# A change to a kernel

A Trainium2 kernel in raw Bass. Each change is traced through the code before it is run; then its result is given, and at the end why.

## The inputs

From the reference program:

~~~python
D_MODEL = 1024
BATCH = 1
SEQ = 1024
DEPTH = 1
ATTN_HEADS = 16
ATTN_KV_HEADS = 4
ATTN_HEAD_DIM = 64
ATTN_GROUPS = ATTN_HEADS // ATTN_KV_HEADS
ATTN_WIDTH = ATTN_HEADS * ATTN_HEAD_DIM
ATTN_KV_WIDTH = ATTN_KV_HEADS * ATTN_HEAD_DIM
WINDOW = 128
ATTN_BLOCK = 128
MLSTM_HEADS = 8
MLSTM_QK_DIM = 64
MLSTM_V_DIM = 128
MLSTM_QK_WIDTH = MLSTM_HEADS * MLSTM_QK_DIM
MLSTM_V_WIDTH = MLSTM_HEADS * MLSTM_V_DIM
MLSTM_CHUNK = 64
CONV_WIDTH = 4
FORGET_BIAS_LO = 3.0
FORGET_BIAS_HI = 6.0
M_INIT = -1e30
RMS_EPS = 1e-6
SPLIT_SIZES = (ATTN_WIDTH, ATTN_KV_WIDTH, ATTN_KV_WIDTH, ATTN_WIDTH,
               MLSTM_QK_WIDTH, MLSTM_QK_WIDTH, MLSTM_V_WIDTH, MLSTM_HEADS, MLSTM_HEADS,
               MLSTM_V_WIDTH, MLSTM_V_WIDTH, D_MODEL, D_MODEL)
SPLIT_IDX = tuple(sum(SPLIT_SIZES[:i + 1]) for i in range(len(SPLIT_SIZES) - 1))
PROJ_WIDTH = sum(SPLIT_SIZES)
F_GATE_OFFSET = sum(SPLIT_SIZES[:8])
kernel_name = 'hybrid_swa_sink_mlstm_gated_merge'
def setup_inputs(seed: int = 0) -> dict:
    key = jax.random.key(seed)
    ks = jax.random.split(key, 12)
    nrm = jax.random.normal
    x = nrm(ks[0], (BATCH, SEQ, D_MODEL), jnp.float32)
    norm_w = 1.0 + 0.02 * nrm(ks[1], (DEPTH, D_MODEL), jnp.float32)
    w_in = nrm(ks[2], (DEPTH, D_MODEL, PROJ_WIDTH), jnp.float32) * (D_MODEL ** -0.5)
    b_in = 0.01 * nrm(ks[3], (DEPTH, PROJ_WIDTH), jnp.float32)
    b_in = b_in.at[:, F_GATE_OFFSET:F_GATE_OFFSET + MLSTM_HEADS].add(
        jnp.linspace(FORGET_BIAS_LO, FORGET_BIAS_HI, MLSTM_HEADS, dtype=jnp.float32))
    attn_sinks = 0.5 * nrm(ks[4], (DEPTH, ATTN_HEADS), jnp.float32)
    conv_w = nrm(ks[5], (DEPTH, CONV_WIDTH, 2 * MLSTM_QK_WIDTH), jnp.float32) * (CONV_WIDTH ** -0.5)
    conv_b = 0.01 * nrm(ks[6], (DEPTH, 2 * MLSTM_QK_WIDTH), jnp.float32)
    mlstm_norm_w = 1.0 + 0.02 * nrm(ks[7], (DEPTH, MLSTM_V_WIDTH), jnp.float32)
    w_branch_attn = nrm(ks[8], (DEPTH, ATTN_WIDTH, D_MODEL), jnp.float32) * (ATTN_WIDTH ** -0.5)
    w_branch_mlstm = nrm(ks[9], (DEPTH, MLSTM_V_WIDTH, D_MODEL), jnp.float32) * (MLSTM_V_WIDTH ** -0.5)
    w_out = nrm(ks[10], (DEPTH, D_MODEL, D_MODEL), jnp.float32) * (D_MODEL ** -0.5)
    final_norm_w = 1.0 + 0.02 * nrm(ks[11], (D_MODEL,), jnp.float32)
    return {'x': x, 'norm_w': norm_w, 'w_in': w_in, 'b_in': b_in, 'attn_sinks': attn_sinks,
            'conv_w': conv_w, 'conv_b': conv_b, 'mlstm_norm_w': mlstm_norm_w,
            'w_branch_attn': w_branch_attn, 'w_branch_mlstm': w_branch_mlstm,
            'w_out': w_out, 'final_norm_w': final_norm_w}
def setup_inputs(seed=0):
    import zlib
    import numpy as np
    out = dict(_drawn_inputs(seed))
    spreads = {}
    factors = {'norm_w': 6.757,
     'attn_sinks': 200.0,
     'conv_b': 64.0,
     'mlstm_norm_w': 110.849,
     'final_norm_w': 22.621}
    for name, (base, spread) in spreads.items():
        noise = np.random.default_rng([zlib.crc32(name.encode()), seed]).standard_normal(out[name].shape)
        drawn = base * np.exp(spread * noise) if base else spread * noise
        out[name] = __import__('jax').numpy.asarray(drawn.astype(out[name].dtype))
    for name, factor in factors.items():
        out[name] = (out[name] * factor).astype(out[name].dtype)
    return out
~~~

## The kernel

This version passes the check below. Parts that the changes do not touch are left out, as marked.

~~~python
import concourse.bass as bass
from concourse import mybir
from contextlib import ExitStack
F32 = mybir.dt.float32
F32R = mybir.dt.float32r
BF16 = mybir.dt.bfloat16
I8 = mybir.dt.int8
ALU = mybir.AluOpType
ACT = mybir.ActivationFunctionType
AXX = mybir.AxisListType.X
ds = bass.ds
P = 128
D = 1024
T = 1024
KT = D // P
NB = T // P
HEADS, KV, HD = 16, 4, 64
GR = HEADS // KV
MH, MK, MV = 8, 64, 128
PAIRS = MH // 2
EPS = 1e-6
NEG = -1e30
BANK = 512
KB = 1024
Q0, K0, V0, Z0 = 0, 1024, 1280, 1536
MQ0, MK0, MV0, MI0, MF0, MO0, MZ0, GA0, GM0 = 2560, 3072, 3584, 4608, 4616, 4624, 5648, 6672, 7696
R_Q, R_K, R_V, R_Z, R_MQ, R_MK, R_MV, R_O, R_MZ, R_GA, R_GM = 0, 8, 10, 12, 20, 24, 28, 36, 44, 52, 60
R_NORM, R_MNORM, R_CONVW, R_CONVB, ROWS = 68, 76, 84, 116, 124
STD_TILES, BM, BO = 5, 5, 13
GATES = 1
TERMS = 3
MMS = 2 * KT * TERMS
KH = KT // 2
PRODUCT = KH * TERMS
PAIR = 7 * PRODUCT
# ... lines 36 to 41 stand in the diff
EARLY = 3
LEAD, TAIL = 12, 20
def slot(t):
    return t % 2
def landed(t):
    return 16 * (t // 2 + 1) + (16 if t >= GATES and slot(t) == slot(GATES) else 0)
def until(eng, sem, value):
    if isinstance(value, int) and value <= 0:
        return
# ... lines 51 to 56 stand in the diff
        body(i)
    body(count - 1)
def final(i, count):
    return isinstance(i, int) and i == count - 1
def attention_at(n, half):
    if n == NB + 2:
        return 3 * PAIR - 6
    return LEAD + (3 * PAIR - LEAD - TAIL) * (2 * n + half) // (2 * NB + 2)
def chunk_at(pairs, c, half):
    each = (pairs * PAIR - PAIR - 24 - 56) // (2 * NB)
    return PAIR + 24 + each * 15 * (2 * c + half) // 16
def chunks_end(pairs):
    return PAIR + 24 + (pairs * PAIR - PAIR - 24 - 56) // (2 * NB) * 2 * NB
def build(nc, x, norm_w, w_in, b_in, sinks, conv_w, conv_b, mnorm_w, wba, wbm, w_out, fnorm_w, out):
    ctx = ExitStack()
    with ctx:
        def sem(name):
            return ctx.enter_context(nc.semaphore(name))
        BASE = 16512
        H_AT = BASE
        W_AT = H_AT + 112 * KB
        EV_AT = W_AT + 34 * KB
# ... lines 79 to 92 left out
        h11, s2, h12, s3 = h_block("h11", 0), h_block("s2", 1), h_block("h12", 2), h_block("s3", 3)
        h22, s1, s4 = h_block("h22", 4), h_block("s1", 5), h_block("s4", 6)
        h21 = s4
# ... lines 96 to 105 left out
        BLOCKS = (h11, s2, h12, s3, h22, s1, s4)
# ... lines 107 to 135 left out
        ev = at("ev", EV_AT, [P, 2, T])
# ... lines 137 to 185 left out
        decay_tab = sb("decay_tab", [P, PAIRS, NB])
# ... lines 187 to 208 left out
        us_hi = sb("us_hi", [P, BANK], F32R)
# ... lines 210 to 229 left out
        scr_uh = nc.dram_tensor("u_sum_high_scratch", [KH, P, BANK], F32).ap()
# ... lines 231 to 233 left out
        scr_g = nc.dram_tensor("gm_scratch", [KT, P, T], F32).ap()
# ... lines 235 to 253 left out
        s_hi = sem("s_hi")
# ... lines 255 to 290 left out
        p7_done = sem("p7_done")
# ... lines 292 to 295 left out
        c12_out = sem("c12_out")
# ... lines 297 to 342 left out
        gm_out = sem("gm_out")
# ... lines 344 to 346 left out
        u_in = [sem(f"u_in{n}") for n in range(7)]
        u_hi = sem("u_hi")
        u_split = sem("u_split")
# ... lines 350 to 373 left out
        def token_half(h):
            return slice(h * BANK, (h + 1) * BANK)
        def q_part(j, h):
            return q_T[:, j, token_half(h)]
        def z_dest(j, h):
            return silu_z[:, j, token_half(h)]
        def ev_part(j, h):
            return ev[:, j, token_half(h)]
        def y_part(o, j, h, half=True):
            part = slice(2 * h, 2 * h + 2) if half else slice(0, 4)
            if o == 0:
                return ev[:, j, :].rearrange("p (a n) -> p a n", a=4)[:, part, :]
            return merged[:, 4 * j + part.start:4 * j + part.stop, 2 * P * (o - 1):2 * P * o]
        def x_part(o, j, h):
            rows = x_more[:, j, :] if o else x_early[:] if j else ev[:, 0, :]
# ... lines 389 to 399 left out
        def mz_dest(j, h):
            return mz[:, j, token_half(h)]
        def a_part(a):
            return lambda j, h: merged[:, ROWS_OF[a][j], token_half(h)]
# ... lines 404 to 438 left out
        def _(sp):
# ... lines 440 to 510 left out
            def mlstm_weights(p):
# ... lines 512 to 520 left out
                for j in range(2):
                    sp.dma_start(ev[:, j, :], scr_u[ds(p + KH * j, 1)].rearrange("a p n -> p (a n)")).then_inc(us_in, 16)
                pair_weights(i + 3, GM0 + 2 * P * p, GM0 + P + 2 * P * p)
                if not final(p, PAIRS):
                    pair_weights(i + 4, MQ0 + P + P * p, MK0 + P + P * p)
            ended(sp, PAIRS, mlstm_weights)
            def branch_weights(a):
                n, (n1, n2) = WPAIRS + a, ROWS_OF[a]
                first, second = slice(n1 * P, (n1 + 1) * P), slice(n2 * P, (n2 + 1) * P)
                def lower_left():
                    sp.wait_ge(sum_made, 4 * n)
                    sp.wait_ge(w2_ready, n)
                    sp.dma_start(w21[:], wba_cols[:, KH:KT, first]).then_inc(w21_in, 16)
                sp.wait_ge(w1_ready, n)
                sp.dma_start(w11[:], wba_cols[:, 0:KH, first]).then_inc(w11_in, 16)
                if a != 1:
                    lower_left()
                if a == 0:
                    sp.wait_ge(p1_done, WPAIRS)
                    tokens_block(0)
                sp.wait_ge(w7_ready, n)
                sp.dma_start(w12[:], wba_cols[:, 0:KH, second]).then_inc(w12_in, 16)
                if a == 1:
# ... lines 544 to 549 stand in the diff
                    src = scr_u[KH * rows:KH * rows + KH, :, token_half(half)]
                else:
# ... lines 552 to 560 stand in the diff
            for n, done in ((1, p6_done), (2, p2_done), (3, p7_done), (4, p4_done), (5, p5_done), (6, p3_done)):
                sp.wait_ge(done, WPAIRS)
                tokens_block(n)
            for a in range(1, BPAIRS):
                branch_weights(a)
            def second_branch_weights(t):
                sp.dma_start(w_raw[slot(t)][:], wbm_cols[:, :, (t - BM) * P:(t - BM + 1) * P]).then_inc(w_in_sem[slot(t)], 16)
            def u_block(n):
                sp.dma_start(UM_f[:, n, 1], scr_m[2 * n:2 * n + 2].rearrange("a p n -> p a n")).then_inc(u_in[n], 16)
            sp.wait_ge(mu_out, 16 * PAIRS)
            sp.wait_ge(w3_ready, SPAIRS)
            second_branch_weights(BM)
            for n, done in enumerate((p1_done, p6_done, p2_done, p7_done)):
                sp.wait_ge(done, SPAIRS)
                u_block(n)
            second_branch_weights(BM + 1)
            def weights(t0, tiles):
                cols = [c if isinstance(c, int) else sp.snap(c) for _, _, c in tiles]
                need = [n if isinstance(n, int) else sp.snap(n) for n in (t0 + j - 1 for j, _, _ in tiles)]
                for (j, src, _), c, n in zip(tiles, cols, need):
# ... lines 581 to 603 left out
            sp.dma_start(ev[:, 0, :], x_rows[:, 0, :]).then_inc(x_in[0], 16)
# ... lines 605 to 636 left out
            sp.wait_ge(gm_out, 16 * PAIRS)
        @block.gpsimd
        def _(pool):
# ... lines 640 to 704 left out
            def low_3(i):
                pool.wait_ge(w3_hi, i + 1)
                low(w22, ring4).then_inc(w3_ready, 1)
# ... lines 708 to 727 left out
                low_6(i)
                fourth_sum(i)
            pool.wait_ge(w1_hi, 1)
            low(w11, ring0).then_inc(w1_ready, 1)
            pool.wait_ge(tile_done, 4)
            sums(0)
            def lows_of_pair(i):
                low_2(i)
                low_7(i)
                low_3(i)
                low_4(i)
                low_5(i)
            def weights_of_pair(i, hook=None):
                lows_of_pair(i)
                sums(i + 1, hook)
            def first_branch_pair(i):
                first_sum(i)
                second_sum(i)
                third_sum()
# ... lines 747 to 755 stand in the diff
                second_sum(i)
                low_6(i)
                third_sum()
                low_2(i)
                fourth_sum(i)
                low_7(i)
                low_3(i)
                low_4(i)
                low_5(i)
            def last_branch_sums():
                pool.wait_ge(us_in, 32 * PAIRS)
                a11, a21, a12, a22 = [ev[:, j, token_half(h)] for j in range(2) for h in range(2)]
                nc.gpsimd.tensor_tensor(a22, a21, a22, ALU.add)
                nc.gpsimd.tensor_tensor(a21, a11, a21, ALU.subtract)
                pool.drain()
                nc.gpsimd.tensor_tensor(a11, a22, a11, ALU.subtract)
                pool.drain()
                nc.gpsimd.tensor_tensor(a12, a12, a11, ALU.subtract).then_inc(us_made, 1)
            weights_of_pair(0)
            with pool.Fori(1, WPAIRS - 3) as i:
                weights_of_pair(i)
            weights_of_pair(WPAIRS - 3, hook=last_branch_sums)
            weights_of_pair(WPAIRS - 2)
            lows_of_pair(WPAIRS - 1)
            first_branch_pair(WPAIRS)
            second_branch_pair(WPAIRS + 1)
            for i in range(WPAIRS + 2, SPAIRS):
                sums(i)
                lows_of_pair(i)
            for j in range(2):
# ... lines 786 to 788 left out
                if j == 1:
                    pool.wait_ge(u_hi, 6 + UM_POOL + 1)
                    pool.wait_ge(u_split, 6 + 2)
                    nc.gpsimd.tensor_tensor(um_part(UM_POOL)[1], um_full(UM_POOL), um_part(UM_POOL)[0].bitcast(F32),
                                            ALU.subtract).then_inc(um_3_ready, 1)
                    pool.wait_ge(u_split, 6 + KT - 1)
# ... lines 795 to 849 left out
        def _(pe):
# ... lines 851 to 926 left out
            def turn_attention_v(n):
                pe.wait_ge(tile_out, 4 + n)
                for c in range(NB):
                    mm = nc.tensor.transpose(ps[:, X[2 * n + c // 4], (c % 4) * P:(c % 4 + 1) * P],
                                             ev[:, n, c * P:(c + 1) * P], ident[:])
# ... lines 932 to 958 left out
            def product_2(i, lo, hi, third):
                if lo == 0:
                    pe.wait_ge(w2_ready, i + 1)
                    until(pe, c12_out, i)
# ... lines 963 to 965 left out
            def product_7(i, lo, hi, third):
# ... lines 967 to 972 left out
                mm = terms(product_bank(3, third), ring3, s3, lo, hi)
# ... lines 974 to 989 left out
            def product_3(i, lo, hi, third):
# ... lines 991 to 993 left out
                mm = terms(product_bank(6, third), ring4, s4, lo, hi)
# ... lines 995 to 1024 left out
            def attention_step(g):
# ... lines 1026 to 1038 left out
                for n in range(NB + 3):
                    more(attention_at(n, 0))
                    m = n - 3
                    if n < NB:
                        if n == 0:
                            pe.wait_ge(k_in, 32 * (g + 1))
                            pe.wait_ge(c11_out, i0)
                            pe.wait_ge(c12_out, i0)
# ... lines 1047 to 1091 left out
            def mlstm_step(p):
                i0 = 13 + 5 * p
                last = final(p, PAIRS)
# ... lines 1095 to 1099 left out
                def turn_v(j):
                    for c in range(NB):
                        mm = nc.tensor.transpose(ps[:, X[2 * j + c // 4], (c % 4) * P:(c % 4 + 1) * P],
                                                 ev[:, j, c * P:(c + 1) * P], ident[:])
# ... lines 1104 to 1114 left out
                pe.wait_ge(c12_out, i0 + 1)
# ... lines 1116 to 1156 left out
                        more(chunk_at(count, c + 1, 0))
                more(chunks_end(count))
                if not last:
                    more(count * PAIR - 14)
                    turn_h(p)
                more(count * PAIR)
            def turn_h(p):
                pe.wait_ge(m_h, p + 1)
                for j in range(2):
                    for c in range(NB):
                        mm = nc.tensor.transpose(ps[:, X[2 * j + c // 4], (c % 4) * P:(c % 4 + 1) * P],
                                                 v1[:, c, j, 0:MV], ident[:])
                mm.then_inc(m_h_turned, 1)
            ended(pe, PAIRS, mlstm_step)
            def first_branch_pair(i):
                def part(bank, weights, tokens, first=False, last=False):
                    for k in range(KH):
                        mm = nc.tensor.matmul(ps[:, bank, :], weights[:, k, :], tokens[:, k, :], start=first and k == 0,
                                              stop=last and k == KH - 1)
# ... lines 1176 to 1190 stand in the diff
                in_parts(0, ring0, w1_ready).then_inc(p1_done, 1)
                pe.wait_ge(w6_hi, i + 1)
                pe.wait_ge(c22_out, i)
                in_parts(1, ring1, w6_ready).then_inc(p6_done, 1)
                pe.wait_ge(w2_hi, i + 1)
                pe.wait_ge(c12_out, i)
                in_parts(2, ring2, w2_ready).then_inc(p2_done, 1)
                pe.wait_ge(w7_hi, i + 1)
                pe.wait_ge(c_out, i)
                in_parts(3, ring3, w7_ready).then_inc(p7_done, 1)
                pe.wait_ge(w4_hi, i + 1)
                pe.wait_ge(a_copied, i + 1)
                in_parts(4, ring0, w4_ready).then_inc(p4_done, 1)
                pe.wait_ge(w5_hi, i + 1)
                pe.wait_ge(b_out, i + 1)
                in_parts(5, ring1, w5_ready).then_inc(p5_done, 1)
                pe.wait_ge(w3_hi, i + 1)
                pe.wait_ge(c11_out, i + 1)
                in_parts(6, ring4, w3_ready).then_inc(p3_done, 1)
            for a in range(BPAIRS):
                if a == 0:
                    first_branch_pair(WPAIRS)
                elif a == 1:
                    pairs(WPAIRS + 1, 0, 3 * PRODUCT)
                    turn_h(PAIRS - 1)
                    pairs(WPAIRS + 1, 3 * PRODUCT, PAIR)
                else:
                    pairs(WPAIRS + a, 0, PAIR)
            def branch(t, s, part, first=None, freed=False, highs=None):
                pe.wait_ge(w_split, t + 1)
                pe.wait_ge(tile_out, t - 1)
                for m in range(MMS):
# ... lines 1223 to 1243 left out
                    mm = nc.tensor.matmul(ps[:, 2 * s + b, :], w[:, k, :], part(k)[(0, 1, 0)[term]][:, token_half(b)],
# ... lines 1245 to 1248 left out
            def um_landed(k):
                if k == UM_POOL:
                    pe.wait_ge(um_3_ready, 1)
                else:
                    pe.wait_ge(u_split, 6 + (k + 1 if k < UM_POOL else k))
            def um_high(k):
                pe.wait_ge(u_hi, 6 + k + 1)
            def branch_m_step(i):
# ... lines 1257 to 1259 left out
                if not later(i):
                    pe.wait_ge(c12_out, SPAIRS)
                branch(BM + 1 + 2 * i, 0, um_part, None, final(i, KT // 2))
            ended(pe, KT // 2, branch_m_step)
            def output_pair(o):
# ... lines 1265 to 1273 left out
                if o >= 2:
                    pe.wait_ge(c12_out, i - 1)
# ... lines 1276 to 1312 left out
        def _(act):
            A = nc.scalar.activation
            def squares_of(t):
                act.wait_ge(x_in[t], 16)
                act.drain()
                A(ev[:, 0, :], xs[:, t, :], ACT.Square, accum_out=sumsq[:, t:t + 1]).then_inc(x_sumsq, 1)
# ... lines 1319 to 1321 left out
            def high_parts(half):
                for k in range(KT):
                    act.wait_ge(x_turned, KT * half + k + 1)
                    A(H[half][k // KH][0][:, k % KH, :], ps[:, BANKS[half][k], :], ACT.Copy,
# ... lines 1326 to 1339 left out
            A(par[:], ps[:, X[3], 0:ROWS], ACT.Copy).then_inc(act_made, 1)
            root(3)
            act.wait_ge(w_in_sem[0], 16)
            A(w_hi[0][:], w_raw[0][:], ACT.Copy).then_inc(first_w_hi, 1)
# ... lines 1344 to 1353 left out
            def high(ring_slot, raw_or_sum):
                return A(ring_slot[0][:], raw_or_sum[:], ACT.Copy)
# ... lines 1356 to 1383 left out
            def keep_a(i, part, third):
                act.wait_ge(p1_done, i + 1)
                A(part, ps[:, product_bank(0, third), :], ACT.Copy).then_inc(a_copied, 1)
            def k_tile(n, t):
                act.wait_ge(tile_done, t + 1)
                A(ev[:, n, :], dense_ps(t), ACT.Identity, bias=par[:, R_K + n:R_K + n + 1]).then_inc(tile_out, 1)
                act.drain()
                act.dma_start(scr_k[2 * n:2 * n + 2].rearrange("a b n -> (a b) n"), ev[:, n, :]).then_inc(k_out[n], 16)
            def v_tile(n):
                act.wait_ge(tile_done, 4 + n)
                act.wait_ge(k_out[n], 16)
                A(ev[:, n, :], dense_ps(3 + n), ACT.Identity, bias=par[:, R_V + n:R_V + n + 1]).then_inc(tile_out, 1)
# ... lines 1396 to 1401 left out
            A(s1[0][:], s1_f[:], ACT.Copy).then_inc(s_hi, 1)
            act.wait_ge(s_made, 2)
            A(s3[0][:], s3_f[:], ACT.Copy).then_inc(s_hi, 1)
            act.wait_ge(s_made, 3)
            A(s2[0][:], s2_f[:], ACT.Copy).then_inc(s_hi, 1)
# ... lines 1407 to 1433 left out
            def gate_tables():
                act.wait_ge(v_turned, 3)
                A(gate_T[:].rearrange("p g h c -> p (g h c)"), ps[:, X[0], 0:2 * P], ACT.Copy).then_inc(act_made, 1)
# ... lines 1437 to 1455 left out
            A(s4[0][:], s4_sum[:], ACT.Copy).then_inc(s_hi, 1)
# ... lines 1457 to 1465 left out
            def attention_step(g):
# ... lines 1467 to 1482 left out
                def after_next(q):
                    if q == 0:
                        act.drain()
                        act.wait_ge(c12_out, i0 + 2)
                        act.dma_start(scr_a[ds(2 * g, 2)].rearrange("a p n -> p a n"), ev[:]).then_inc(ga_out, 16)
# ... lines 1488 to 1501 left out
                def tanh_z(m):
                    j, h = m % 2, m // 2
                    if m < 2:
                        if m == 0:
                            act.drain()
                            act.wait_ge(c12_out, i0 + 1)
# ... lines 1508 to 1511 left out
                for n in range(NB + 3):
                    retire(attention_at(n, 0))
                    if 3 <= n < EARLY + 3:
# ... lines 1515 to 1518 left out
                        A(by_half(u_early[:, :, m * P:(m + 1) * P]), pv_both, ACT.Copy).then_inc(attn_copied, 1)
                    if n < NB:
# ... lines 1521 to 1524 left out
                        A(pr[:], both_blocks[:, :, 1, :], ACT.Copy).then_inc(cur_copied, 1)
                    if 1 <= n <= NB:
                        earlier = probs[(n - 1) % 2]
                        act.wait_ge(inverse_ready, NB * g + n)
                        for h in range(GR):
                            ins = A(earlier[:, h, :], earlier[:, h, :], ACT.Copy, scale=row_inv[:, h:h + 1])
# ... lines 1531 to 1544 left out
                    if n == (7 if final(g, KV) else 9):
                        act.wait_ge(u_half, g + 1)
                        act.dma_start(scr_u[ds(2 * g, 2)].rearrange("a p n -> p a n")[:, :, token_half(0)],
                                      silu_z[:, :, token_half(0)]).then_inc(u_half_out, 16)
# ... lines 1549 to 1552 left out
                act.dma_start(scr_u[ds(2 * g, 2)].rearrange("a p n -> p a n")[:, :, token_half(1)],
                              silu_z[:, :, token_half(1)]).then_inc(u_out, 16)
# ... lines 1555 to 1563 left out
            def mlstm_step(p):
                i0 = 13 + 5 * p
                last = final(p, PAIRS)
# ... lines 1567 to 1571 left out
                def after_v(q):
                    if q == 0:
                        if later(p):
                            act.wait_ge(gm_out, 16 * p)
                        else:
                            act.wait_ge(ga_out, 16 * KV)
                    after(q, i0, ev_part(0, 0))
                def after_mz(q):
                    if q == 0:
                        if later(p):
                            act.wait_ge(mu_out, 16 * p)
                        else:
                            act.wait_ge(scores_done, NB * KV)
                    after(q, i0 + 1, mz_dest(0, 0))
                def after_o(q):
                    if q == 0:
                        act.wait_ge(m_conv, 2 * (p + 1))
                    after(q, i0 + 2, raw_part(0, 0))
                def after_gm(q):
                    if q == 0:
                        act.drain()
                        act.wait_ge(c12_out, i0 + 3)
                        for j in range(2):
                            A(raw[:, j, 3:], raw[:, j, 3:], ACT.Tanh, scale=0.5).then_inc(o_tanh, 1)
# ... lines 1596 to 1602 stand in the diff
                        store_gm(p)
                        act.wait_ge(mz_used, 6 * (p + 1))
                    after(q, i0 + 4, raw_part(0, 0))
                def retire(position):
                    for q in range(done[0], position // PRODUCT):
                        if q < 7:
                            after_v(q)
                        elif q < 14:
                            after_mz(q - 7)
                        elif q < 21:
                            after_o(q - 14)
                        elif q < 28:
                            after_gm(q - 21)
                        else:
                            after_next(q - 28)
                    done[0] = max(done[0], position // PRODUCT)
                def tanh_z(m):
                    j, h = m % 2, m // 2
                    if m == 0:
                        act.drain()
                        act.wait_ge(c12_out, i0 + 2)
# ... lines 1624 to 1636 left out
                act.wait_ge(c12_out, i0)
                first_tap(1, mk_T)
                for gate in range(4):
                    A(tok_gate[:, :, gate, :], gate_T[:, gate, ds(2 * p, 2), :].rearrange("p h c -> p c h"), ACT.Copy,
                      scale=0.5 * MK ** -0.5 if gate == 1 else 1.0)
                A(pair_decay[:], decay_tab[:, ds(p, 1), :].rearrange("p a c -> p (a c)"), ACT.Copy)
                A(pair_norm[:], par[:, ds(R_MNORM + 2 * p, 2)], ACT.Copy, scale=0.25)
# ... lines 1644 to 1652 left out
                def place_v(j):
                    act.wait_ge(m_v_turned, 2 * p + j + 1)
                    for b in range(2):
                        ins = A(v1[:, 4 * b:4 * b + 4, j, 0:MV],
                                ps[:, X[2 * j + b], :].rearrange("p (c n) -> p c n", n=P), ACT.Copy)
                    ins.then_inc(m_v_ready, 1)
                retire(PAIR + PRODUCT)
                act.wait_ge(m_qk, 2 * p + 2)
                place_v(0)
                def sum_squares(c):
                    act.drain()
                    act.wait_ge(m_den, 8 * p + c + 1)
                    for j in range(2):
                        if j:
                            act.drain()
                        ins = A(junk[:], v1[:, c, j, 0:MV], ACT.Square, scale=den_inv[:, c, j:j + 1],
                                accum_out=sumsq[:, 2 * c + j:2 * c + j + 1])
                    return ins
                for c in range(NB + 1):
                    retire(chunk_at(count, c, 0))
# ... lines 1673 to 1679 stand in the diff
                        act.dma_start(scr_uh[ds(p, 1)].rearrange("a p n -> p (a n)"), us_hi[:].bitcast(F32)).then_inc(us_out, 16)
                        act.dma_start(scr_us[:, :, ds(p, 1)].rearrange("j h a p n -> p (j h) (a n)"),
                                      ev[:].rearrange("p j (h n) -> p (j h) n", h=2)).then_inc(us_out, 16)
                    if c == 0:
                        place_v(1)
                    if c > 1:
                        m = c - 1
                        act.wait_ge(m_prod, 8 * p + c)
                        act.wait_ge(m_state, 8 * p + m)
                        for j in range(2):
                            ins = A(inter[:, j, :], inter_ps(slice(0, P), j), ACT.Copy, scale=tok_gate[:, m, 1, j:j + 1])
                        ins.then_inc(m_inter, 1)
                    if c < NB:
                        if c == 0:
                            act.wait_ge(c_masked, p + 1)
                        if c == 1:
                            act.wait_ge(m_prod, 8 * p + 1)
                        for j in range(2):
                            ins = A(dmat[:, j, :], c_rows[j][:, c * P:(c + 1) * P], ACT.Exp, bias=tok_gate[:, c, 0, j:j + 1])
# ... lines 1699 to 1718 left out
            def store_gm(p):
                act.drain()
                act.wait_ge(c12_out, 13 + 5 * p + 4)
                act.dma_start(scr_g[ds(2 * p, 2)].rearrange("a p n -> p a n"), ev[:]).then_inc(gm_out, 16)
            def block_high(n):
                act.wait_ge(u_in[n], 16)
                A(BLOCKS[n][0][:], u_raw[n][:], ACT.Copy).then_inc(u_hi, 1)
            ended(act, PAIRS, mlstm_step)
            act.wait_ge(ga_out, 16 * KV)
            def gate_row(j, stored, k):
                act.dma_start(ev[:, j, :], stored[ds(k, 1)].rearrange("a p n -> p (a n)")).then_inc(gate_in[j], 16)
            def gate_tanh_of(j, n):
                act.wait_ge(gate_in[j], 16 * n)
                A(ev[:, j, :], ev[:, j, :], ACT.Tanh, scale=0.5).then_inc(gate_tanh, 1)
            def first_high(t):
                s = slot(t)
                act.wait_ge(w_in_sem[s], landed(t))
                A(w_hi[s][:], w_raw[s][:], ACT.Copy).then_inc(first_w_hi, 1)
            for a in range(BPAIRS):
                i, last = WPAIRS + a, a == BPAIRS - 1
                for q in range(7):
                    if q == 0 and a == 0:
                        act.wait_ge(m_prod, NB * PAIRS)
                    if q == 0 and a == 1:
                        act.wait_ge(mz_used, 6 * PAIRS)
                    if q == 0 and a == 3:
                        act.wait_ge(m_h_turned, PAIRS)
                    after(q, i, a_part(a)(0, 0), last)
# ... lines 1747 to 1753 stand in the diff
                            act.wait_ge(gm_out, 16 * PAIRS)
                        else:
                            act.wait_ge(a_gated, 2 * a)
                        for j in range(2):
                            gate_row(j, scr_a, ROWS_OF[a][j])
                    if q == 1 and a == 2:
                        act.wait_ge(mu_ready, PAIRS)
                        act.dma_start(scr_m[KT - 2:KT].rearrange("a p n -> p a n"), mz[:]).then_inc(mu_out, 16)
                    if q == 4 and last:
                        act.wait_ge(w6_ready, SPAIRS)
# ... lines 1764 to 1770 stand in the diff
                            gate_row(j, scr_a, ROWS_OF[a][j])
                    if q == 6:
                        if last:
                            act.wait_ge(p3_done, SPAIRS)
                            first_high(BM + 1)
                        for j in range(2):
                            gate_tanh_of(j, a + 1)
            def output_high(hi, f):
                A(hi[:], f[:], ACT.Copy).then_inc(wo_hi_ready, 1)
            for n in range(KT):
                i, j = divmod(n, 2)
                if n < 2:
                    act.wait_ge(a_gated, KT - 1 + n)
                else:
                    act.wait_ge(merged_ready, n - 1)
                gate_row(j, scr_g, n)
                if n >= 1:
                    gate_tanh_of((n - 1) % 2, KT // 2 + (n - 1) // 2 + 1)
                if n == 1:
                    act.wait_ge(mu_out, 16 * PAIRS)
# ... lines 1791 to 1815 left out
            def o_high(n, src):
                return A(o_ring[n][0][:], src, ACT.Copy)
# ... lines 1818 to 1831 left out
            def first_high_2(part):
                A(o_ring[2][0][:, part, :], merged_part(1, 0, 0)[:, part, :], ACT.Copy).then_inc(w2_hi, 1)
# ... lines 1834 to 1857 left out
            def again_high(n, block):
                act.wait_ge(wo_again[n + 2], 16)
                A(block[0][:], f_again[n][:], ACT.Copy).then_inc(wo_hi_ready, 1)
# ... lines 1861 to 1872 left out
            def o_head(o):
# ... lines 1874 to 1876 left out
                A(y_part(o, 1, 0), o_bank(O_BANKS[o % 2][0]), ACT.Copy, scale=0.5).then_inc(a_copied, 1)
                o_high_4(o)
            o_head(0)
            for o in range(OPAIRS):
# ... lines 1881 to 1917 left out
                if not last:
                    square(o, c12_out, 1, 0)
                else:
# ... lines 1921 to 1923 left out
                    A(c21, c21, ACT.Copy, scale=rstd[:, 0:1]).then_inc(res_root, 1)
                    for a in range(2):
                        act.wait_ge(c12_out, SPAIRS + OPAIRS + a)
# ... lines 1927 to 1934 left out
            A(last_half, last_half, ACT.Copy, scale=rstd[:, 1:2]).then_inc(res_root, 1)
# ... lines 1936 to 1938 left out
        def _(dve):
# ... lines 1940 to 1987 left out
            def low_part(s, full, n):
                dve.wait_ge(s_hi, n)
# ... lines 1990 to 1996 left out
            low_part(s3, s3_f, 2)
# ... lines 1998 to 2040 left out
            def c12(i, row, part, third):
                dve.wait_ge(p3_done, i + 1)
                biased(part(1, 0), product_bank(6, third), row, part(1, 0)).then_inc(c12_out, 1)
# ... lines 2044 to 2060 left out
            dve.wait_ge(s_hi, 4)
            V.tensor_tensor(s4[1][:], s4_sum[:], s4[0][:].bitcast(F32), ALU.subtract).then_inc(s_ready, 1)
# ... lines 2063 to 2175 left out
            def mlstm_step(p):
                i0 = 13 + 5 * p
                last = final(p, PAIRS)
# ... lines 2179 to 2181 left out
                def after_v(q):
                    if q == 1:
                        if later(p):
                            dve.wait_ge(gm_out, 16 * p)
                        else:
                            dve.wait_ge(ga_out, 16 * KV)
                    after(q, i0, (R_MV + 2 * p, R_MV + 2 * p + 1), ev_part)
                def after_mz(q):
                    if q == 1:
                        if later(p):
                            dve.wait_ge(mu_out, 16 * p)
                        else:
                            dve.wait_ge(scores_done, NB * KV)
                    after(q, i0 + 1, (R_MZ + 2 * p, R_MZ + 2 * p + 1), mz_dest)
                def after_o(q):
                    after(q, i0 + 2, (R_O + 2 * p, R_O + 2 * p + 1), raw_part)
                def after_gm(q):
                    after(q, i0 + 3, (R_GM + 2 * p, R_GM + 2 * p + 1), ev_part)
                    if last:
                        if q == 2:
                            gated_z(p, 1)
                            block_low(0)
                        if q == 5:
                            block_low(1)
                        if q == 6:
# ... lines 2207 to 2213 stand in the diff
                    for q in range(done[0], position // PRODUCT):
                        if q < 7:
                            after_v(q)
                        elif q < 14:
                            after_mz(q - 7)
                        elif q < 21:
                            after_o(q - 14)
                        elif q < 28:
                            after_gm(q - 21)
                        else:
                            after_next(q - 28)
                    done[0] = max(done[0], position // PRODUCT)
                def taps(j, dst, lo=1, hi=4):
                    for n in range(lo, hi):
                        w = par[:, ds(R_CONVW + 8 * (3 - n) + 4 * j + p, 1)]
                        if n > 1:
                            dve.drain()
                        ins = V.scalar_tensor_tensor(dst[:], raw[:, j, 3 - n:T + 3 - n], w, dst[:], ALU.mult, ALU.add)
                    return ins
# ... lines 2233 to 2252 left out
                for j in range(2):
                    by_block = c_rows[j][:].rearrange("p (c n) -> p c n", n=P)
                    ins = V.tensor_tensor(by_block, by_block, causal[:].unsqueeze(1).to_broadcast([P, NB, P]), ALU.add)
                ins.then_inc(c_masked, 1)
                def silu_z_part(m):
                    j, h = m % 2, m // 2
                    dve.wait_ge(mz_tanh, 4 * p + m + 1)
                    V.scalar_tensor_tensor(mz_dest(j, h), mz_part[:], 1.0, mz_dest(j, h), ALU.add, ALU.mult)\
                        .then_inc(mz_used, 1)
                def branch_sums():
                    dve.wait_ge(us_in, 32 * (p + 1))
                    dve.sem_inc(passed, 1)
                    a11, a21, a12, a22 = [ev[:, j, token_half(h)] for j in range(2) for h in range(2)]
                    V.tensor_tensor(a22, a21, a22, ALU.add)
                    V.tensor_tensor(a21, a11, a21, ALU.subtract)
                    dve.drain()
                    V.tensor_tensor(a11, a22, a11, ALU.subtract)
                    dve.drain()
                    V.tensor_tensor(a12, a12, a11, ALU.subtract).then_inc(us_made, 1)
# ... lines 2272 to 2278 stand in the diff
                    num = ps[:, X[2], 0:2 * (MV + 1)]
                    h_c = v1[:, c].rearrange("p j n -> p (j n)")
                    if c:
                        dve.wait_ge(m_inter, 7 * p + c)
                    if c < NB - 1:
                        first, second = [state_ps(slice(0, P), half) for half in range(2)]
                        if c == 0:
                            V.tensor_copy(state[:], first)
                        else:
                            V.scalar_tensor_tensor(state[:], state[:], pair_decay[:, c:c + 1], first, ALU.mult, ALU.add)
                        dve.drain()
                        V.tensor_tensor(state[:], state[:], second, ALU.add)
                    if c == 0:
                        V.tensor_copy(h_c, num).then_inc(m_state, 1)
                    else:
                        V.tensor_tensor(h_c, num, inter[:].rearrange("p j n -> p (j n)"), ALU.add).then_inc(m_state, 1)
                def denominators(c):
                    dve.drain()
                    d = v1[:, c, :, MV]
# ... lines 2298 to 2341 left out
            def normalised_h(p, low_made=None):
# ... lines 2343 to 2345 left out
                V.tensor_tensor(rstd[:], rstd[:], den_inv[:].rearrange("p c j -> p (c j)"), ALU.mult)
                dve.drain()
                hv = v1[:].rearrange("p c j n -> p (c j) n")[:, :, 0:MV]
                if low_made is not None:
                    dve.wait_ge(low_made, WPAIRS + 2)
                V.tensor_tensor(hv, hv, rstd[:].unsqueeze(2).to_broadcast([P, 2 * NB, MV]), ALU.mult).then_inc(m_h, 1)
            def gated_h(p):
                dve.drain()
                dve.wait_ge(m_h_turned, p + 1)
                for j in range(2):
                    for b in range(2):
                        ins = V.scalar_tensor_tensor(mz_dest(j, b), ps[:, X[2 * j + b], :], pair_norm[:, j:j + 1],
                                                     mz_dest(j, b), ALU.mult, ALU.mult)
                ins.then_inc(mu_ready, 1)
            def gated_z(p, j):
                dve.wait_ge(o_tanh, 2 * p + j + 1)
                V.scalar_tensor_tensor(mz[:, j, :], raw[:, j, 3:], 1.0, mz[:, j, :], ALU.add, ALU.mult)\
                    .then_inc(mz_used, 1)
            def weights_low(ring_slot, raw_or_sum, high_made, ready):
# ... lines 2365 to 2371 stand in the diff
                n = ROWS_OF[a][j]
                dve.wait_ge(gate_tanh, 2 * a + j + 1)
                V.scalar_tensor_tensor(merged[:, n, :], ev[:, j, :], 1.0, merged[:, n, :], ALU.add, ALU.mult)\
                    .then_inc(a_gated, 1)
            def second_low(k):
                dve.wait_ge(u_hi, 6 + k + 1)
                V.tensor_tensor(um_part(k)[1], um_full(k), um_part(k)[0].bitcast(F32), ALU.subtract).then_inc(u_split, 1)
            for a in range(BPAIRS):
                i, last = WPAIRS + a, a == BPAIRS - 1
# ... lines 2381 to 2387 stand in the diff
                    elif q in (1, 2):
                        gated_a(a - 1, q - 1)
                    if a == 1 and q == 4:
                        gated_h(PAIRS - 1)
                    if last and q in (4, 5):
                        for k in ((0,), range(1, KT))[q - 4]:
                            if k != UM_POOL:
                                second_low(k)
            dve.drain()
            for j in range(2):
                gated_a(BPAIRS - 1, j)
            def output_low(n, lo, hi, f):
                dve.wait_ge(wo_hi_ready, n)
                return V.tensor_tensor(lo[:], f[:], hi[:].bitcast(F32), ALU.subtract)
            def first_low_2(part):
                V.tensor_tensor(o_ring[2][1][:, part, :], merged_part(1, 0, 0)[:, part, :],
                                o_ring[2][0][:, part, :].bitcast(F32), ALU.subtract).then_inc(w2_ready, 1)
            for n in range(KT):
                i, j = divmod(n, 2)
# ... lines 2407 to 2428 left out
                def gated(part):
                    ins = V.scalar_tensor_tensor(ev[:, j, part], ev[:, j, part], 1.0, dense_ps(BM + j)[:, part],
# ... lines 2431 to 2434 left out
                    return V.tensor_tensor(merged[:, n, part], merged[:, n, part], ev[:, j, part], ALU.add)
# ... lines 2436 to 2486 left out
            for o in range(OPAIRS):
# ... lines 2488 to 2544 left out
                if not last:
                    dve.wait_ge(p3_done, i + 1)
                    half_of(bank_c, c12, c12).then_inc(c12_out, 1)
                else:
                    for a in range(2):
                        dve.wait_ge(p3_done, i + 1 + a)
                        V.scalar_tensor_tensor(c12[:, a, :], ps[:, (bank_c, bank_a)[a], 2 * P * a:2 * P * a + 2 * P], 0.5,
                                               c12[:, a, :], ALU.mult, ALU.add).then_inc(c12_out, 1)
# ... lines 2553 to 2588 left out
~~~

## The check

Each version is built for the chip and then run in the instruction-level simulator with its race detector on. The run must end, and the outputs must be finite and agree with the reference within bounds. A version can fail by a data race, a semaphore race, a deadlock, NaN or inf, wrong values, a read of memory that it has not written, or a refusal by the build. The simulator fills memory that was never written with NaN and refuses most reads of bytes that still belong to an earlier tile.

## Change 1, to the kernel above

~~~diff
--- before.py
+++ after.py
@@ -36,6 +36,7 @@
 WPAIRS = 32
 BPAIRS = KT // 2
 SPAIRS = WPAIRS + BPAIRS
+SPLIT = 3
 ROWS_OF = ((3, 4), (1, 2), (0, 5), (6, 7))
 OPAIRS = NB // 2
 BANK_A, BANK_B, BANK_C, BANK_D = 2, 3, 0, 1
@@ -51,6 +52,8 @@
     eng.wait_ge(sem, value)
 def later(i):
     return not (isinstance(i, int) and i == 0)
+def block_count(n):
+    return n + 1 if n < SPLIT else n
 def ended(eng, count, body):
     body(0)
     with eng.Fori(1, count - 1) as i:
@@ -544,6 +547,9 @@
                     lower_left()
                 sp.wait_ge(w3_ready, n)
                 sp.dma_start(w22[:], wba_cols[:, KH:KT, second]).then_inc(w22_in, 16)
+                if a == 1:
+                    sp.wait_ge(c12_out, WPAIRS)
+                    sp.dma_start(scr_g[KT - 2:KT].rearrange("a p n -> p a n"), ev[:]).then_inc(gm_out, 16)
             def tokens_block(n):
                 if n in (0, 2, 4):
                     half, rows = ((0, 0), None, (0, 1), None, (1, 1))[n]
@@ -552,9 +558,9 @@
                     j, h = {1: (0, 0), 3: (0, 1), 5: (1, 1), 6: (1, 0)}[n]
                     src = scr_us[j, h]
                 into = u_raw[n][:]
-                if n == 6:
-                    sp.dma_start(s4[0][:].bitcast(F32), scr_uh.rearrange("k p n -> p k n")).then_inc(u_in[n], 16)
-                    into = s4[1][:].bitcast(F32)
+                if n == SPLIT:
+                    sp.dma_start(s3[0][:].bitcast(F32), scr_uh.rearrange("k p n -> p k n")).then_inc(u_in[n], 16)
+                    into = s3[1][:].bitcast(F32)
                 sp.dma_start(into, src.rearrange("k p n -> p k n")).then_inc(u_in[n], 16)
             branch_weights(0)
             sp.wait_ge(us_out, 32 * PAIRS)
@@ -747,9 +753,9 @@
                 low_1(i)
                 low_6(i)
                 fourth_sum(i)
+                low_3(i)
                 low_4(i)
                 low_5(i)
-                low_3(i)
             def second_branch_pair(i):
                 first_sum(i)
                 low_1(i)
@@ -1176,15 +1182,15 @@
                     return mm
                 def in_parts(n, ring_slot, w_low):
                     hi, lo = BLOCKS[n]
-                    if n < 6:
-                        pe.wait_ge(u_hi, n + 1)
+                    if n != SPLIT:
+                        pe.wait_ge(u_hi, block_count(n))
                     else:
                         pe.wait_ge(u_in[n], 32)
                     part(product_bank(n, None), ring_slot[0], hi, first=True)
                     pe.wait_ge(w_low, i + 1)
                     part(product_bank(n, None), ring_slot[1], hi)
-                    if n < 6:
-                        pe.wait_ge(u_split, n + 1)
+                    if n != SPLIT:
+                        pe.wait_ge(u_split, block_count(n))
                     return part(product_bank(n, None), ring_slot[0], lo, last=True)
                 pe.wait_ge(w1_hi, i + 1)
                 pe.wait_ge(c21_out, i)
@@ -1596,7 +1602,7 @@
                         act.wait_ge(us_out, 32 * (p + 1))
                     after(q, i0 + 3, ev_part(0, 0))
                     if last:
-                        for n in {1: (0,), 4: (1,), 5: (2, 3), 6: (4,)}.get(q, ()):
+                        for n in {1: (0,), 4: (1,), 5: (2,), 6: (4,)}.get(q, ()):
                             block_high(n)
                 def after_next(q):
                     if q == 0:
@@ -1673,7 +1679,7 @@
                     if c == us_chunk:
                         act.wait_ge(us_made, 2 * p + 1)
                         act.sem_inc(passed, 1)
-                        A(us_hi[:], ev[:, 1, token_half(0)], ACT.Copy).then_inc(s_hi, 1)
+                        A(us_hi[:], ev[:, 0, token_half(1)], ACT.Copy).then_inc(s_hi, 1)
                     if c == us_store:
                         act.drain()
                         act.wait_ge(us_made, 2 * p + 2)
@@ -1747,7 +1753,7 @@
                     if a == 0 and q == 0:
                         block_high(5)
                     if a == 0 and q == 2:
-                        store_gm(PAIRS - 1)
+                        block_high(6)
                         head_roots(PAIRS - 1)
                     if q == (3 if a else 5) and not last:
                         if a == 0:
@@ -1764,7 +1770,7 @@
                         act.wait_ge(w5_ready, SPAIRS)
                         first_high(BM)
                         for k in range(KT):
-                            act.wait_ge(u_in[k // 2], 32)
+                            act.wait_ge(u_in[k // 2], 48 if k // 2 == SPLIT else 32)
                             A(um_part(k)[0], um_full(k), ACT.Copy).then_inc(u_hi, 1)
                         act.wait_ge(a_gated, 2 * a)
                         for j in range(2):
@@ -2207,7 +2213,6 @@
                             weights_low(ring2, w21, w2_hi, w2_ready)
                             block_low(2)
                             weights_low(ring3, w12, w7_hi, w7_ready)
-                            block_low(3)
                 def after_next(q):
                     after(q, i0 + 4, (R_MQ + 1 + p, R_MK + 1 + p), raw_part)
                 def retire(position):
@@ -2272,7 +2277,7 @@
                 def branch_sum_low():
                     dve.wait_ge(s_hi, 4 + p + 1)
                     dve.sem_inc(passed, 1)
-                    part = ev[:, 1, token_half(0)]
+                    part = ev[:, 0, token_half(1)]
                     V.tensor_tensor(part.bitcast(F32R), part, us_hi[:].bitcast(F32), ALU.subtract).then_inc(us_made, 1)
                 def advance(c):
                     dve.wait_ge(m_prod, 8 * p + c + 1)
@@ -2365,7 +2370,7 @@
                 dve.wait_ge(high_made, WPAIRS + 1)
                 V.tensor_tensor(ring_slot[1][:], raw_or_sum[:], ring_slot[0][:].bitcast(F32), ALU.subtract).then_inc(ready, 1)
             def block_low(n):
-                dve.wait_ge(u_hi, n + 1)
+                dve.wait_ge(u_hi, block_count(n))
                 V.tensor_tensor(BLOCKS[n][1][:], u_raw[n][:], BLOCKS[n][0][:].bitcast(F32), ALU.subtract).then_inc(u_split, 1)
             ended(dve, PAIRS, mlstm_step)
             def gated_a(a, j):
@@ -2381,7 +2386,7 @@
                 for q in range(7):
                     after(q, i, (None, None), a_part(a))
                     if a == 0:
-                        if q < 2:
+                        if q < 3:
                             block_low(4 + q)
                         if q == 6:
                             normalised_h(PAIRS - 1, w2_ready)
~~~

### Trace

1. Hunks in order.
- SPLIT = 3 and `block_count(n)`: pure Python.
- SP `branch_weights`: for a == 1 a store of `ev` to `scr_g[KT - 2:KT]`, after `c12_out >= WPAIRS`, raising `gm_out` by 16.
- `tokens_block`: the pre-split pair of loads moves from n = 6 (`s4`) to n = 3 (`s3`).
- Pool `first_branch_pair`: `low_3` moves ahead of `low_4` and `low_5`.
- PE `in_parts`: the special case moves to n = 3, with the other counts from `block_count`.
- ACT `after_gm`: `block_high(3)` is dropped.
- ACT `us_hi` source: `ev[:, 1, half 0]` becomes `ev[:, 0, half 1]`.
- ACT branch a = 0, q = 2: `store_gm(PAIRS - 1)` becomes `block_high(6)`.
- ACT wait on `u_in[3]`: 32 becomes 48.
- DVE: `block_low(3)` is dropped; the low part moves to `ev[:, 0, half 1]`; `block_low` waits `block_count(n)`; `block_low(4 + q)` runs for q < 3.

2. Does the pre-split quarter match its loader? The list `[ev[:, j, token_half(h)] for j in range(2) for h in range(2)]` binds a11 = (0,0), a21 = (0,1), a12 = (1,0), a22 = (1,1). The loader maps 3 to (0,1) and 6 to (1,0). The new split therefore takes a21, which is block 3. `scr_uh` holds its high part and `scr_us[0, 1]` its low part. The (1,0) quarter stays whole and block 6 loads it into `u_raw[6]`. Values agree.

3. Is a21 final when ACT reads it? Its only write is the second operation, `a21 = a11 - a21`. A drain follows, and `us_made` comes with the fourth operation, in both the DVE and the Pool form. The first operation also reads a21, and it too precedes the drain. ACT waits `us_made >= 2p + 1`; DVE waits `s_hi >= 4 + p + 1` before overwriting; the stores wait `us_made >= 2p + 2`. For p = 3 the chain is Pool, ACT, DVE, ACT: `us_made` 7, `s_hi` 8, `us_made` 8. Closed.

4. Is `s3` free when loaded? `product_7` reads `s3` in `terms(product_bank(3, third), ring3, s3, lo, hi)`. The SP loop pairs n = 3 with `p7_done >= 32`, the last ordinary pair. Both halves may then be overwritten. Each is half of an `h_block`, as `s4`'s were, so shape and dtype agree. The two DMAs share `u_in[3]`; PE waits for the full total, 32, so no partial count can pass. The Trainium skill's DMA page says only the full increment means that the data landed.

5. Does `u_raw[6]` exist, and is its destination free? The old code evaluated `into = u_raw[n][:]` for n = 6 before replacing it, so the entry exists. Its address is in left-out lines. `BLOCKS[6]` is `s4`, and the load waits `p3_done >= 32`, after the last `product_3` read of `s4`. If `u_raw[6]` is the low half of `s4`, as the in-place form suggests, the bytes are free. The printed lines show no other owner.

6. The `u_hi` count: ACT makes blocks 0 (q 1), 1 (q 4), 2 (q 5), 4 (q 6), then 5 at a = 0, q = 0, and 6 at q = 2. The values are 1, 2, 3, 4, 5, 6. `block_count` gives 1, 2, 3 and then 4, 5, 6 for n = 4, 5, 6. The total of 6 keeps `u_hi, 6 + k + 1` right.

7. `u_split`: DVE does lows 0, 1, 2 in the gm pair, then 4, 5, 6 at q = 0, 1, 2 of a = 0. The total is again 6, so `um_landed` and the Pool waits hold. PE waits 4 for n = 4, 5 for n = 5 and 6 for n = 6.

8. Could these waits cycle? `block_low(6)` at q = 2 needs ACT's `block_high(6)`, which needs `u_in[6] >= 16`. SP issues that load after `p3_done >= 32`, and its earlier waits concern pair 31 or `us_out`. PE needs `u_split >= 6` only in its seventh product, after p5. No printed wait of these calls depends on that product. Closed.

9. `u_in[3]` later: 32 from the tokens, then `u_block(3)` adds 16 after `p7_done >= SPAIRS`. For k = 6 and 7, k // 2 = 3, and the wait is 48. For k // 2 = 0, 1, 2 the totals are 16 + 16 = 32. Had 32 remained, the wait would pass early; 48 closes it.

10. The moved `gm` store. Old index: ds(6, 2); new: 6:8. Old wait: 13 + 15 + 4 = 32 = `WPAIRS`. Addresses and thresholds are the same. Are ACT's writes to `ev` ordered for SP without ACT's drain? `keep_a` raises `a_copied` with the write. The DVE consumers that form the quarters must follow it; the exact lines are left out. `c12` is the last DVE update of the pair. PE likewise waits `c12_out, i0 + 1` in the value step whose `turn_v` reads `ev`, an example of another engine using this signal, though lines nearby are left out. This supports the order but does not fully show it.

11. Who overwrites `ev` after the store? ACT at a = 0, q = 5 waits `gm_out >= 16 * PAIRS` before `gate_row`. That is 64: 48 from the first three stores and 16 from SP. Could the fourth store satisfy an earlier wait for 48? ACT and DVE wait for 48 in `after_v` of p = 3, and `c12_out` reaches 32 only after DVE has passed it and finished gm. The ACT wait precedes gm too, since PE needs `a_copied`. No ambiguity.

12. Can ACT's wait at q = 5 deadlock with SP? SP needs `w1_ready`, `w7_ready`, `w2_ready` and `w3_ready` at 33, and `sum_made` at 132. Pool gives w1, the sums and w3; DVE gives w2 and w7 in gm. `low_3(32)` needs `w3_hi >= 33`. `lows_of_pair` already takes `low_3` before `low_4`, and PE's product 4 needs `w4_ready`, so in ordinary pairs the w3 high precedes product 4. The same ordering puts it before q = 5 here. The moved `low_3` lets `w3_ready` rise sooner and still follows `fourth_sum`, as in `second_branch_pair`.

13. Removing `store_gm` on ACT also removes a drain and a `c12_out` wait ahead of `head_roots`. Does `head_roots` lean on them? Its body is left out. For the wait, PE's third branch product follows `c12_out >= 32`, and later ACT writes to `ev` follow `gm_out`. For the drain, `after_gm` at q = 0 has one: position 264, beyond the chunk loop's last retire at 84 + 24 + 150 = 258. The `sum_squares` results printed as belonging to that loop are then drained. A tail call in unseen lines would leave a small doubt.

14. Later pairs read `s3` and `s4` through the same PE queue after `in_parts` has waited for both. `scr_g` rows 6 and 7 are read by ACT after its `gm_out` wait of 64. No stale read appears.

15. Forecast: every count and quarter agrees. The riskiest new access is SP's read of `ev`, closed before by `sp.wait_ge(c12_out, WPAIRS)` and after by ACT's `gm_out` wait. The residual risks are a race there or around the lost drain, both in unseen lines. A pass is expected.

Verdict before the run: it passes the check (chance of passing: 80 in 100).

### Result

The version passed the check. It also gave the right result on a Trainium2 chip.

## Why change 1 passed

A near version failed with a data race:

~~~text
RaceCondition: Single-core race (core 0)
READ(u_m_f_67) without proper synchronization with prior op WRITE(u_m_f_67) that updates u_in3 to 48, but this READ only waited on u_in3 >= 32. The prior op is SDMA packets on HWDGE queue of SP (qSPDynamicHW) engines 0,1,2,3,4,5,6,7,8,9,10,11,12,13,14,15 (#195 on engine 0).
Prior Instruction I-808 :  SP DMACopy wait:S[p7_done]>=36 out=[dt.float32@u_m_f_67_set+14336:[[16384, 128], [1024, 2], [1, 1024]]] in=[dt.float32@m_scratch_set+786432:[[1024, 128], [131072, 2], [1, 1024]]] queue=qSPDynamicHW mode=Copy oob_is_err=True cce_op=AluOpType.bypass single_packet=False ant_dge_precooked=True  update:S[u_in3]+=16
[cut]
~~~

From that version to this one:

~~~diff
--- before.py
+++ after.py
@@ -1771,5 +1771,5 @@
                         first_high(BM)
                         for k in range(KT):
-                            act.wait_ge(u_in[k // 2], 32)
+                            act.wait_ge(u_in[k // 2], 48 if k // 2 == SPLIT else 32)
                             A(um_part(k)[0], um_full(k), ACT.Copy).then_inc(u_hi, 1)
                         act.wait_ge(a_gated, 2 * a)
~~~

Moving the pre-split quarter from block 6 to block 3 makes `tokens_block(3)` issue two DMAs on one semaphore: `scr_uh` into `s3[0]` and `scr_us` into `s3[1]`, each raising `u_in[3]` by 16, so it stands at 32 before the second branch starts. `u_block(3)` then loads two planes of `UM_f` and raises it to 48. Block 6 had the double load before, and `u_block` runs only for four values, 0 to 3, so the old uniform wait of 32 was enough.

The line that keeps the change right is `act.wait_ge(u_in[k // 2], 48 if k // 2 == SPLIT else 32)`. For k = 6 and 7 it waits for all three DMAs; for k // 2 = 0, 1, 2 the total is 16 + 16 = 32.

The near version kept 32. Its message names the pair's write: the SP copy waiting `p7_done>=36`, from `m_scratch` into `u_m_f`, updating `u_in3` to 48, and a read that "only waited on u_in3 >= 32". That read is likely the ACT copy from `um_full(k)`, k = 6, whose wait is the only line that differs. The deciding rule, that the wait must count every increment up to the one guarding the bytes, comes from the message and the code; the DMA page agrees that only the full increment means landed data.

The trace in hindsight. The forecast was right, and step 9 decided it: it counted 32 + 16 = 48 and said that 32 would pass early, which the near version's message confirms. One clause of step 13 is unsupported: `sum_squares` is defined before the chunk loop and no printed line calls it, so its results are not "printed as belonging to that loop". Steps 2 to 4, 6, 7 and 11 recount correctly: `u_hi` and `u_split` both end at 6, and `gm_out` at 48 + 16 = 64. Step 5 (the address of `u_raw[6]`), step 10 (the order of ACT's writes to `ev` before SP's store) and step 13 (the body of `head_roots`) rested on left-out lines. The passing run reports no race there in the simulator, and the chip run gave the right result, though one right result does not prove an ordering on the chip.

To carry over. When a change moves an extra DMA onto another semaphore of an array, recount every later wait on that semaphore: a threshold shared across the array may already be met by the added increment before the load it guards has landed.
